# A change to a kernel

A Trainium2 kernel in raw Bass. Each change is traced through the code before it is run; then its result is given, and at the end why.

## The inputs

From the reference program:

~~~python
D_MODEL = 1024
BATCH = 1
SEQ = 256
DEPTH = 2
HEAD_DIM = 64
N_Q_HEADS = 8
N_KV_HEADS = 2
Q_PER_KV = N_Q_HEADS // N_KV_HEADS
ATTN_WIDTH = N_Q_HEADS * HEAD_DIM
KV_WIDTH = N_KV_HEADS * HEAD_DIM
CONV_WIDTH = D_MODEL - ATTN_WIDTH
MIX_WIDTH = ATTN_WIDTH + CONV_WIDTH
N_MIX_HEADS = MIX_WIDTH // HEAD_DIM
Q_END = ATTN_WIDTH
K_END = Q_END + KV_WIDTH
V_END = K_END + KV_WIDTH
CB_END = V_END + CONV_WIDTH
CC_END = CB_END + CONV_WIDTH
IN_WIDTH = CC_END + CONV_WIDTH
WINDOW = 128
ATTN_BLOCK = 128
ROPE_THETA = 10000.0
CONV_K = 3
D_FF = 3584
N_EXPERTS = 8
TOP_K = 2
MOE_BLOCK = 128
N_DENSE = (DEPTH + 1) // 2
N_MOE = DEPTH // 2
NORM_EPS = 1e-5
NEG_INF = -1e30
MAX_POS_OFFSET = 4096
kernel_name = 'hybrid_swa_sink_shortconv_moe_trunk'
_drawn_inputs = setup_inputs
def setup_inputs(seed: int = 0) -> dict:
    key = jax.random.key(seed)
    ks = jax.random.split(key, 18)
    f32 = jnp.float32
    nrm = lambda k, shape, scale: jax.random.normal(k, shape, f32) * scale
    x = jax.random.normal(ks[0], (BATCH, SEQ, D_MODEL), f32)
    offset = jax.random.randint(ks[1], (BATCH,), 0, MAX_POS_OFFSET, dtype=jnp.int32)
    positions = offset[:, None] + jnp.arange(SEQ, dtype=jnp.int32)[None, :]
    return {
        'x': x,
        'positions': positions,
        'attn_norm_w': 1.0 + nrm(ks[2], (DEPTH, D_MODEL), 0.02),
        'w_in': nrm(ks[3], (DEPTH, D_MODEL, IN_WIDTH), D_MODEL ** -0.5),
        'attn_sinks': nrm(ks[4], (DEPTH, N_Q_HEADS), 0.5),
        'conv_w': nrm(ks[5], (DEPTH, CONV_K, CONV_WIDTH), CONV_K ** -0.5),
        'head_norm_w': 1.0 + nrm(ks[6], (DEPTH, MIX_WIDTH), 0.02),
        'w_out': nrm(ks[7], (DEPTH, MIX_WIDTH, D_MODEL), MIX_WIDTH ** -0.5),
        'ffn_norm_w': 1.0 + nrm(ks[8], (DEPTH, D_MODEL), 0.02),
        'dense_w_gate': nrm(ks[9], (N_DENSE, D_MODEL, D_FF), D_MODEL ** -0.5),
        'dense_w_up': nrm(ks[10], (N_DENSE, D_MODEL, D_FF), D_MODEL ** -0.5),
        'dense_w_down': nrm(ks[11], (N_DENSE, D_FF, D_MODEL), D_FF ** -0.5),
        'router_w': nrm(ks[12], (N_MOE, D_MODEL, N_EXPERTS), D_MODEL ** -0.5),
        'moe_w_gate': nrm(ks[13], (N_MOE, N_EXPERTS, D_MODEL, D_FF), D_MODEL ** -0.5),
        'moe_w_up': nrm(ks[14], (N_MOE, N_EXPERTS, D_MODEL, D_FF), D_MODEL ** -0.5),
        'moe_w_down': nrm(ks[15], (N_MOE, N_EXPERTS, D_FF, D_MODEL), D_FF ** -0.5),
        'final_norm_w': 1.0 + nrm(ks[16], (D_MODEL,), 0.02),
    }
def setup_inputs(seed=0):
    import zlib
    import numpy as np
    out = dict(_drawn_inputs(seed))
    spreads = {}
    factors = {'attn_sinks': 22.439, 'final_norm_w': 8.157}
    for name, (base, spread) in spreads.items():
        noise = np.random.default_rng([zlib.crc32(name.encode()), seed]).standard_normal(out[name].shape)
        drawn = base * np.exp(spread * noise) if base else spread * noise
        out[name] = __import__('jax').numpy.asarray(drawn.astype(out[name].dtype))
    for name, factor in factors.items():
        out[name] = (out[name] * factor).astype(out[name].dtype)
    return out
~~~

## The kernel

This version passes the check below. Parts that the changes do not touch are left out, as marked.

~~~python
from contextlib import ExitStack
import numpy as np
import concourse.bass as bass
from concourse import mybir
F32 = mybir.dt.float32
F32R = mybir.dt.float32r
BF16 = mybir.dt.bfloat16
I32 = mybir.dt.int32
U32 = mybir.dt.uint32
ALU = mybir.AluOpType
ACT = mybir.ActivationFunctionType
AX = mybir.AxisListType.X
P = 128
HEAD = 64
N_Q, N_KV = 8, 2
# ... lines 16 to 31 left out
def trunk(nc, x, positions, attn_norm_w, w_in, attn_sinks, conv_w, head_norm_w, w_out, ffn_norm_w,
          dense_w_gate, dense_w_up, dense_w_down, router_w, moe_w_gate, moe_w_up, moe_w_down,
          final_norm_w, out):
    _, S, D = x.shape
    L = w_in.shape[0]
    IN = w_in.shape[2]
    F = dense_w_gate.shape[2]
    E = moe_w_gate.shape[1]
    T = S // P
    K = D // P
    AW = N_Q * HEAD
    CW = D - AW
    K0, V0 = AW, AW + N_KV * HEAD
    B0, C0, H0 = V0 + N_KV * HEAD, V0 + N_KV * HEAD + CW, V0 + N_KV * HEAD + 2 * CW
    NH = D // HEAD
    CH = 512
    STEPS = F // CH
    HALF = HEAD // 2
    assert T == 2 and K == 8 and F % CH == 0 and L == 2 and IN == 4 * CH + CH // 2
    IN_UNITS = 9
    MIX_UNITS = IN_UNITS + 4
    FFN_UNITS = 6 * STEPS
    SMALL = T + 2
    MIX = [0, MIX_UNITS + FFN_UNITS]
    FFN = [MIX_UNITS, 2 * MIX_UNITS + FFN_UNITS]
    with ExitStack() as ctx:
        def sb(name, shape, dt=F32, at=ctx):
            return at.enter_context(nc.sbuf_tensor(name, shape, dt))
        def sem(name):
            return ctx.enter_context(nc.semaphore(name))
        ps = ctx.enter_context(nc.psum_tensor("ps", [P, 8, CH], F32))
# ... lines 63 to 65 left out
        x_sb = sb("x_sb", [P, T, D])
        xn = sb("xn", [P, T, D])
# ... lines 68 to 73 left out
        w_row = sb("w_row", [P, D])
# ... lines 75 to 86 left out
        rstd = sb("rstd", [P, T])
# ... lines 88 to 104 left out
        before = sb("before", [P, P], BF16)
# ... lines 106 to 126 left out
        proj = sb("proj", [P, T, IN], at=mixer_region)
        k_twice = sb("k_twice", [P, T, N_KV, 2, HEAD], at=mixer_region)
        qT = sb("qT", [P, N_Q // 2, S], at=mixer_region)
        kT = sb("kT", [P, N_KV, S], at=mixer_region)
        sc = [sb("sc0", [P, 2, 4, P], at=mixer_region), sb("sc1", [P, 2, 4, 2 * P], at=mixer_region)]
        pT = sb("pT", [P, 3 * N_Q, P], at=mixer_region)
        u_shift = [sb(f"u_shift{i}", [P, T, CW], at=mixer_region) for i in (1, 2)]
        conv_row = sb("conv_row", [P, CONV_K, CW], at=mixer_region)
# ... lines 135 to 142 left out
        t_hi = sb("t_hi", [P, T, D], F32R)
        t_lo = sb("t_lo", [P, T, D], F32R)
# ... lines 145 to 148 left out
        s_raw = [sem(f"raw_landed{i}") for i in range(RAW)]
        s_hi, s_lo, s_used = sem("hi_written"), sem("lo_written"), sem("unit_used")
        s_x, s_norm_w, s_small, s_wrow, s_conv = sem("x_landed"), sem("norm_w_landed"), sem("small_landed"), sem("w_row_landed"), sem("conv_w_landed")
        s_const = sem("constants_built")
        s_cols, s_colsb = sem("norm_cols_turned"), sem("norm_cols_copied")
        s_ang, s_trig = sem("angles_ready"), sem("sin_cos_ready")
        s_ssq, s_rstd, s_xn, s_diag = (sem("squares_summed"), sem("rstd_ready"), sem("rows_normed"),
# ... lines 156 to 162 stand in the diff
        s_pT, s_pTA, s_pTD = sem("probs_turned"), sem("probsT_copied_by_act"), sem("probsT_copied_by_dve")
        s_o, s_attn = sem("attention_ready"), sem("attention_normed")
        s_u = [sem("conv_input_a"), sem("conv_input_b")]
        s_shift = [sem("shift_landed_a"), sem("shift_landed_b")]
        s_conv_done = [sem("conv_done_a"), sem("conv_done_b")]
        s_silu, s_hid = sem("silu_done"), sem("hidden_ready")
        s_hT, s_hhi, s_hlo = sem("hidden_turned"), sem("hT_hi_written"), sem("hT_lo_written")
        s_y0, s_yhi, s_ylo = sem("y_first_half"), sem("y_hi_written"), sem("y_lo_written")
        s_logitT, s_logitTc = sem("logitsT_ready"), sem("logitsT_copied")
        s_rw, s_logit, s_top, s_e2, s_chosen, s_prefix, s_route = (
            sem("router_split"), sem("logits_ready"), sem("top_found"), sem("gap_exp_done"), sem("chosen_ready"),
            sem("prefix_ready"), sem("routes_ready"))
        s_tok, s_tokhi, s_toklo = sem("tokens_scaled"), sem("tokens_hi"), sem("tokens_lo")
        s_pick, s_gath, s_xhi, s_xlo = sem("pick_built"), sem("tokens_gathered"), sem("xe_hi_written"), sem("xe_lo_written")
        s_pkT, s_pickT, s_scat, s_added = (sem("pick_turned"), sem("pickT_copied"), sem("y_scattered"),
# ... lines 178 to 189 stand in the diff
            u = proj[:, :, C0 + a:C0 + b]
            eng.tensor_tensor(u, u, proj[:, :, H0 + a:H0 + b], ALU.mult).then_inc(s_u[half], 1)
        def conv(eng, link, l, half):
            a, b = half * CW // 2, (half + 1) * CW // 2
            u = proj[:, :, C0 + a:C0 + b]
# ... lines 195 to 197 left out
            eng.wait_ge(s_shift[half], 64 * (l + 1))
            eng.wait_ge(s_conv, 16 * (l + 1))
            eng.tensor_tensor(u2, u2, tap(0), ALU.mult)
            link(eng.tensor_tensor(u1, u1, tap(1), ALU.mult))
            eng.tensor_tensor(u, u, tap(2), ALU.mult)
            link(eng.tensor_tensor(u2, u2, u1, ALU.add))
            link(eng.tensor_tensor(u2, u2, u, ALU.add))
            eng.tensor_tensor(xn[:, :, AW + a:AW + b], proj[:, :, B0 + a:B0 + b], u2,
                              ALU.mult).then_inc(s_conv_done[half], 1)
        def no(u):
            return u[0] + RAW * u[1]
        def load_unit(sp, u, view):
            s, d = u
            if s >= RAW:
                sp.wait_ge(s_lo, no(u) - RAW + 1)
            k = view.shape[1]
            dst = raw[s % RAW][:].rearrange("p (k n) -> p k n", k=k)
            sp.dma_start(dst, view).then_inc(s_raw[s % RAW], 16)
        def split_hi(act, u):
            s, d = u
            act.wait_ge(s_raw[s % RAW], 16 * (s // RAW + 1 + d))
            if s >= SPLIT:
                act.wait_ge(s_used, no(u) - SPLIT + 1)
            act.copy(hi[s % SPLIT][:], raw[s % RAW][:]).then_inc(s_hi, 1)
        def split_lo(dve, u):
            s, d = u
            dve.wait_ge(s_hi, no(u) + 1)
            dve.tensor_tensor(lo[s % SPLIT][:], raw[s % RAW][:], hi[s % SPLIT][:].bitcast(F32),
                              ALU.subtract).then_inc(s_lo, 1)
# ... lines 227 to 229 left out
        def gate_unit(base, c, h, d=0):
            return (base + h, d) if c == 0 else (base + 4 + h, d)
        def up_unit(base, c, h, d=0):
            return (base + 2 + h, d) if c == 0 else (base + 6 + h, d)
        def down_unit(base, h, d=0):
            return (base + 8 + h, d)
        def last_unit(base, h, d=0):
            return (base + FFN_UNITS - 2 + h, d)
# ... lines 238 to 253 stand in the diff
                        load_unit(sp, (MIX[l] + IN_UNITS + 2 * c + h, 0),
                                  src[:, 4 * h:4 * h + 4, c * CH:(c + 1) * CH])
                for half in range(2):
                    sp.wait_ge(s_u[half], l + 1)
                    a, b = half * CW // 2, (half + 1) * CW // 2
                    for i, us in enumerate(u_shift):
                        s = i + 1
                        sp.dma_start(us[s:P, :, a:b], proj[0:P - s, :, C0 + a:C0 + b]).then_inc(s_shift[half], 16)
                        sp.dma_start(us[0:s, 1, a:b], proj[P - s:P, 0, C0 + a:C0 + b]).then_inc(s_shift[half], 16)
            def swiglu(base, gate_w, up_w, down_w, e, d0):
                def gate_up(c, col, d):
                    for h in range(2):
                        load_unit(sp, gate_unit(base, c, h, d), gate_w[:, bass.ds(K * e + 4 * h, 4), bass.ds(col, CH)])
                    for h in range(2):
                        load_unit(sp, up_unit(base, c, h, d), up_w[:, bass.ds(K * e + 4 * h, 4), bass.ds(col, CH)])
                gate_up(0, 0, d0)
                with sp.Fori(1, STEPS) as c:
                    d = d0 + (c - 1)
                    gate_up(1, CH * c, d)
                    for h in range(2):
                        load_unit(sp, down_unit(base, h, d), down_w[:, bass.ds(e * (F // P) + 4 * c - 4 + 2 * h, 2), :])
# ... lines 275 to 280 stand in the diff
                   dense_w_down.rearrange("l (k p) n -> p (l k) n", p=P), 0, 0)
            mixer(1)
            moe = (moe_w_gate.rearrange("l e (k p) n -> p (l e k) n", p=P),
                   moe_w_up.rearrange("l e (k p) n -> p (l e k) n", p=P),
                   moe_w_down.rearrange("l e (k p) n -> p (l e k) n", p=P))
            with sp.Fori(0, E) as e:
                swiglu(FFN[1], *moe, e, STEPS * e)
            sp.wait_ge(s_route, 1)
            passes = sp.value_load(passes_i[0:1, 0:1], min_val=1, max_val=2)
            with sp.If(passes > 1):
                with sp.Fori(0, E) as e:
                    swiglu(FFN[1], *moe, e, STEPS * e + STEPS * E)
            for h in range(2):
                load_unit(sp, (FFN[1] + h, passes * (STEPS * E)), moe[0][:, 4 * h:4 * h + 4, 0:CH])
            for t in range(T):
                sp.wait_ge(s_xn, T * L + t + 1)
                sp.dma_start(out[0, t * P:(t + 1) * P, :], xn[:, t, :]).then_inc(s_out, 16)
            sp.wait_ge(s_out, 16 * T)
        @block.gpsimd
        def _(pool):
            chain = [0]
            def link(ins):
                chain[0] += 1
                ins.then_inc(s_poolc, 1)
                pool.wait_ge(s_poolc, chain[0])
# ... lines 306 to 309 left out
            for i in range(HALF):
                last = pool.memset(freq[:, i:i + 1], float(inv_freq[i]))
            last.then_inc(s_const, 1)
# ... lines 313 to 321 left out
            def rsqrt(i):
                pool.wait_ge(s_ssq, 4 * (i + 1))
                link(pool.tensor_tensor(var[:], ssq[:, :, 0], ssq[:, :, 1], ALU.add))
                link(pool.tensor_scalar(var[:], var[:], 1.0 / D, EPS, ALU.mult, ALU.add))
                pool.tensor_tensor(rstd[:], var[:], half_neg[:], ALU.pow).then_inc(s_rstd, 1)
            for l in range(L):
# ... lines 328 to 338 stand in the diff
            pool.wait_ge(s_wrow, 32)
        @block.scalar
        def _(act):
            issued = [0]
            def ahead(n):
                for u in range(issued[0], n):
                    split_hi(act, (u, 0))
                issued[0] = max(issued[0], n)
# ... lines 347 to 352 left out
            def squares(i, n, added=None):
                for t in range(T):
                    if added is None:
                        act.wait_ge(s_x, 16)
                    else:
                        act.wait_ge(s_added, added + T * n + t + 1)
                    cols = slice(n * CH, (n + 1) * CH)
                    act.activation(xn[:, t, cols], x_sb[:, t, cols], ACT.Square,
                                   accum_out=ssq[:, t, n:n + 1]).then_inc(s_ssq, 1)
            def turn_hi(j, banks):
                for b in banks:
                    act.wait_ge(s_turn, 4 * j + b + 1)
                    for i in range(2):
                        k = 2 * b + i
                        last = act.mul(xT_hi[:, k, :], ps[:, turn_bank(j, b), i * S:(i + 1) * S], norm_col(j, k))
                    last.then_inc(s_thi, 1)
            act.wait_ge(s_cols, 1)
            act.copy(norm_cols[:], ps[:, 0, 0:6 * K]).then_inc(s_colsb, 1)
# ... lines 371 to 385 stand in the diff
                        s = sc[t][:, h % 2, h // 2, :]
                        last = act.activation(s, s, ACT.Exp, bias=neg_m[:, t, h:h + 1],
                                              accum_out=row_sum[:, t, h:h + 1])
                    last.then_inc(s_exp, 1)
                ahead(base + 4)
                act.wait_ge(s_rstd, 2 * l + 1)
# ... lines 392 to 397 left out
                ahead(base + 6)
                copy_out(1)
                ahead(base + 8)
                copy_out(2)
                ahead(base + 9)
                act.wait_ge(s_qkT, l + 1)
                act.mul(qT[:, 0:2, :], ps[:, 4, :], HEAD ** -0.5).then_inc(s_qkA, 1)
                act.copy(kT[:], ps[:, 6, :]).then_inc(s_qkA, 1)
                act.activation(warm[:], half_neg[:], ACT.Exp)
                ahead(base + 10)
# ... lines 408 to 417 left out
                ahead(base + 12)
                act.wait_ge(s_conv_done[0], l + 1)
                act.wait_ge(s_conv_done[1], l + 1)
                act.activation(squared[:, :, AW:D], xn[:, :, AW:D], ACT.Square).then_inc(s_hsq, 1)
                for i, t in enumerate((1, 0)):
                    act.wait_ge(s_attn, T * l + i + 1)
                    act.activation(squared[:, t, 0:AW], xn[:, t, 0:AW], ACT.Square).then_inc(s_hsq, 1)
                turn_hi(3 * l + 1, range(4))
                ahead(base + MIX_UNITS + 1)
                squares(2 * l + 1, 0, 8 * l)
                if l == 0:
                    ahead(base + MIX_UNITS + 2)
                    squares(1, 1, 0)
                    turn_hi(2, range(4))
                else:
# ... lines 433 to 435 left out
                    ahead(base + MIX_UNITS + 2)
            def silu_step(g, u, dense):
                act.wait_ge(s_used, no(u) + 1)
                act.wait_ge(s_hid, g) if not (isinstance(g, int) and g == 0) else None
                if dense:
                    act.activation(silu[:], ps[:, 0:2, :], ACT.Silu).then_inc(s_silu, 1)
                else:
                    act.activation(silu[:, 0:CH], ps[:, 0, :], ACT.Silu).then_inc(s_silu, 1)
            def hidden_hi(base, g, gm, prev_down, dense):
                if dense:
# ... lines 446 to 452 left out
            def swiglu(base, g0, gm0, d0, dense, pick_e=None):
                ustart = issued[0] - base if dense else 2
                for i in range(ustart, 4):
                    split_hi(act, (base + i, d0))
                silu_step(g0, gate_unit(base, 0, 1, d0), dense)
# ... lines 458 to 460 left out
                split_hi(act, (base + 4, d0))
                split_hi(act, (base + 5, d0))
                with act.Fori(1, STEPS) as c:
                    d = d0 + (c - 1)
                    b = base + 4
                    split_hi(act, (b + 2, d))
                    split_hi(act, (b + 3, d))
                    silu_step(g0 + c, gate_unit(base, 1, 1, d), dense)
                    hidden_hi(base, g0 + c - 1, gm0 + c - 1, (b - 1, d), dense)
                    for i in range(4, 8):
                        split_hi(act, (b + i, d))
            mixer(0)
            swiglu(FFN[0], 0, 0, 0, True)
            hidden_hi(FFN[0], STEPS - 1, 0, (FFN[0] + FFN_UNITS - 3, 0), True)
            issued[0] = FFN[0] + FFN_UNITS
            ahead(FFN[0] + FFN_UNITS + 2)
            mixer(1)
            for t in range(T):
                act.wait_ge(s_tok, t + 1)
                act.copy(t_hi[:, t, :], xn[:, t, :]).then_inc(s_tokhi, 1)
# ... lines 481 to 487 left out
            act.wait_ge(s_route, 1)
            passes = act.value_load(passes_i[0:1, 0:1], min_val=1, max_val=2)
            with act.Fori(0, passes * E) as e:
# ... lines 491 to 504 stand in the diff
        def _(dve):
            issued = [0]
            chain = [0]
            def ahead(n):
                for u in range(issued[0], n):
                    split_lo(dve, (u, 0))
                issued[0] = max(issued[0], n)
            def link(ins):
                chain[0] += 1
                ins.then_inc(s_dvec, 1)
                dve.wait_ge(s_dvec, chain[0])
            def wide(ap, n):
                return ap.unsqueeze(1).to_broadcast([P, n, ap.shape[1]])
            def rope_tables():
# ... lines 519 to 521 left out
                for t in range(T):
                    last = dve.tensor_scalar(ang[:, t, :], freq[:], gap[:, t:t + 1], None, ALU.mult)
                link(last)
                magic = 1.5 * 2 ** 23
                link(dve.tensor_scalar(turns[:], ang[:], 1 / TWO_PI, magic, ALU.mult, ALU.add))
                link(dve.tensor_scalar(turns[:], turns[:], magic, None, ALU.subtract))
                link(dve.tensor_scalar(turns_hi[:], turns[:], magic * 4096, None, ALU.add))
                link(dve.tensor_scalar(turns_hi[:], turns_hi[:], magic * 4096, None, ALU.subtract))
                link(dve.tensor_tensor(turns[:], turns[:], turns_hi[:], ALU.subtract))
                for part in parts_of_two_pi(12, 3):
                    for n in (turns_hi, turns):
                        link(dve.scalar_tensor_tensor(ang[:], n[:], -part, ang[:], ALU.mult, ALU.add))
                pi = float(np.nextafter(np.float32(np.pi), np.float32(0)))
                link(dve.tensor_scalar(ang[:], ang[:], pi, -pi, ALU.min, ALU.max))
                link(dve.scalar_tensor_tensor(turns[:], ang[:], -1.0, ang[:], ALU.mult, ALU.max))
                dve.tensor_scalar(turns[:], turns[:], -1.0, float(np.pi / 2), ALU.mult, ALU.add).then_inc(s_ang, 1)
            def turn_lo(j, banks):
                for b in banks:
                    dve.wait_ge(s_thi, 4 * j + b + 1)
                    for i in range(2):
                        k = 2 * b + i
                        last = dve.scalar_tensor_tensor(xT_lo[:, k, :], ps[:, turn_bank(j, b), i * S:(i + 1) * S],
                                                        norm_col(j, k), xT_hi[:, k, :].bitcast(F32),
                                                        ALU.mult, ALU.subtract)
                    last.then_inc(s_tlo, 1)
            def rope(l, t):
                qk = proj[:, t, 0:V0]
# ... lines 549 to 551 left out
                dve.tensor_tensor(by_cos.rearrange("p (n d) -> p n d", d=HALF),
                                  qk.rearrange("p (n d) -> p n d", d=HALF), wide(cos[:, t, :], n), ALU.mult)
                link(dve.tensor_tensor(by_sin.rearrange("p (n d) -> p n d", d=HALF),
                                       qk.rearrange("p (n d) -> p n d", d=HALF), wide(sin[:, t, :], n), ALU.mult))
                c, s, q = (a.rearrange("p (h x d) -> p h x d", x=2, d=HALF) for a in (by_cos, by_sin, qk))
                for x, op in ((0, ALU.subtract), (1, ALU.add)):
                    dve.tensor_tensor(q[:, 0:N_Q, x, :], c[:, 0:N_Q, x, :], s[:, 0:N_Q, 1 - x, :], op)
                    for i in range(2):
                        last = dve.tensor_tensor(k_twice[:, t, :, i, x * HALF:(x + 1) * HALF],
                                                 c[:, N_Q:, x, :], s[:, N_Q:, 1 - x, :], op)
                last.then_inc(s_rope, 1)
            def add(bank, n, stride=1):
                for t in range(T):
                    xs = x_sb[:, t, n * CH:(n + 1) * CH]
                    dve.tensor_tensor(xs, ps[:, bank + stride * t, :], xs, ALU.add).then_inc(s_added, 1)
            def head_rsqrt():
                link(dve.tensor_scalar(var_h[:], ssq_h[:], 1.0 / HEAD, EPS, ALU.mult, ALU.add))
                link(dve.tensor_scalar(rstd_h[:].bitcast(I32), var_h[:].bitcast(I32), -0.5, float(0x5f3759df),
                                       ALU.mult, ALU.add))
                for _ in range(3):
                    link(dve.tensor_tensor(newton[:], rstd_h[:], rstd_h[:], ALU.mult))
                    link(dve.scalar_tensor_tensor(newton[:], newton[:], -0.5, var_h[:], ALU.mult, ALU.mult))
                    link(dve.scalar_tensor_tensor(rstd_h[:], newton[:], 1.5, rstd_h[:], ALU.add, ALU.mult))
# ... lines 575 to 580 stand in the diff
                if l == 0:
                    rope_tables()
                ahead(base + 6)
                dve.wait_ge(s_pjo, 4 * l + 2)
                dve.wait_ge(s_trig, 1)
                for t in range(T):
                    if t:
                        dve.wait_ge(s_rope, T * l + t)
                    rope(l, t)
                    ahead(base + 7 + t)
                if l == 0:
                    dve.wait_ge(s_rw, 1)
                    dve.tensor_tensor(router_lo[:], router[:], router_hi[:].bitcast(F32),
                                      ALU.subtract).then_inc(s_rw, 1)
                dve.wait_ge(s_qkT, l + 1)
                dve.tensor_scalar(qT[:, 2:4, :], ps[:, 5, :], HEAD ** -0.5, None, ALU.mult).then_inc(s_qkD, 1)
                ahead(base + 9)
# ... lines 598 to 600 left out
                for i in range(2):
                    dve.wait_ge(s_score, 3 * l + 2 + i)
                    dve.tensor_tensor(sc[1][:, 0, 2 * i:2 * i + 2], ps[:, 4 + i, :], wide(mask[:], 2), ALU.add)
                    last = dve.tensor_tensor(sc[1][:, 1, 2 * i:2 * i + 2], ps[:, 6 + i, :], wide(mask[:], 2),
                                             ALU.add)
                link(last)
                for t in (1, 0):
                    if t == 0:
                        dve.wait_ge(s_masked, l + 1)
                    link(dve.tensor_reduce(smax[:, t, :].rearrange("p (i x) -> p x i", x=2), sc[t][:], AX, ALU.max))
                    link(dve.tensor_tensor(m_sb[:, t, :], smax[:, t, :], sinks[:, l, :], ALU.max))
# ... lines 612 to 624 stand in the diff
                conv(dve, link, l, 1)
                dve.wait_ge(s_exp, 3 * (l + 1))
                dve.wait_ge(s_esink, l + 1)
                link(dve.tensor_tensor(den[:], row_sum[:], sink_e[:], ALU.add))
                link(dve.reciprocal(rden[:], den[:]))
                for i, t in enumerate((1, 0)):
                    dve.wait_ge(s_o, T * l + i + 1)
                    dve.tensor_tensor(xn[:, t, 0:AW].rearrange("p (h d) -> p h d", d=HEAD),
                                      ps[:, t, :].rearrange("p (h d) -> p h d", d=HEAD),
                                      rden[:, t, :].unsqueeze(2).to_broadcast([P, N_Q, HEAD]),
                                      ALU.mult).then_inc(s_attn, 1)
                for i, part in enumerate(((slice(0, T), slice(N_Q, NH)), (1, slice(0, N_Q)), (0, slice(0, N_Q)))):
# ... lines 637 to 643 left out
                    last = dve.tensor_reduce(ssq_h[:, t, heads], sq, AX, ALU.add)
                link(last)
                head_rsqrt()
                for i in range(2):
                    heads = slice(i * N_Q, (i + 1) * N_Q)
                    y = xn[:, :, i * AW:(i + 1) * AW].rearrange("p t (h d) -> p t h d", d=HEAD)
                    dve.tensor_tensor(y, y, rstd_h[:, :, heads].unsqueeze(3).to_broadcast([P, T, N_Q, HEAD]),
                                      ALU.mult).then_inc(s_xn, 1)
                turn_lo(3 * l + 1, range(4))
                for n in range(2):
                    ahead(base + (MIX_UNITS if n == 0 else MIX_UNITS + 2 - l))
# ... lines 655 to 658 left out
                if l == 0:
                    dve.wait_ge(s_rstd, 2)
                    for t in range(T):
                        last = dve.tensor_scalar(diag[:, t, :], ident[:], rstd[:, t:t + 1], None, ALU.mult)
                    last.then_inc(s_diag, 1)
# ... lines 664 to 670 stand in the diff
                if not (isinstance(g, int) and g == 0):
                    dve.wait_ge(s_hlo, g)
                if dense:
                    dve.tensor_tensor(hid[:], ps[:, 2:4, :], silu[:], ALU.mult).then_inc(s_hid, 1)
                else:
                    dve.tensor_tensor(hid[:, 0:CH], ps[:, 2, :], silu[:, 0:CH], ALU.mult).then_inc(s_hid, 1)
            def hidden_lo(g, dense):
                dve.wait_ge(s_hhi, g + 1)
                if dense:
                    dve.tensor_tensor(hT_lo[:], hid[:], hT_hi[:].bitcast(F32), ALU.subtract).then_inc(s_hlo, 1)
                else:
                    dve.tensor_tensor(hT_lo[:, :, 0:P], ps[:, 1, :], hT_hi[:, :, 0:P].bitcast(F32),
                                      ALU.subtract).then_inc(s_hlo, 1)
            def swiglu(base, g0, d0, dense, between=None):
                ustart = issued[0] - base if dense else 2
                for i in range(ustart, 4):
                    split_lo(dve, (base + i, d0))
                split_lo(dve, (base + 4, d0))
                if between:
                    between()
                split_lo(dve, (base + 5, d0))
                hidden(g0, up_unit(base, 0, 1, d0), dense)
                with dve.Fori(1, STEPS) as c:
                    d = d0 + (c - 1)
                    b = base + 4
                    split_lo(dve, (b + 2, d))
                    split_lo(dve, (b + 3, d))
                    hidden_lo(g0 + c - 1, dense)
                    split_lo(dve, (b + 4, d))
                    split_lo(dve, (b + 5, d))
                    hidden(g0 + c, up_unit(base, 1, 1, d), dense)
                    split_lo(dve, (b + 6, d))
                    split_lo(dve, (b + 7, d))
            mixer(0)
            swiglu(FFN[0], 0, 0, True)
            hidden_lo(STEPS - 1, True)
            issued[0] = FFN[0] + FFN_UNITS
            ahead(FFN[0] + FFN_UNITS + 2)
            dve.wait_ge(s_y0, 1)
            add(4, 0, 2)
# ... lines 711 to 724 stand in the diff
            link(last)
            for t in range(T):
                last = dve.max(top[:, t, :], logits[:, t, :])
            link(last)
            for t in range(T):
                last = dve.max_index(top_at[:, t, :], top[:, t, :], logits[:, t, :])
            dve.tensor_tensor(gap[:], top[:, :, 1], top[:, :, 0], ALU.subtract).then_inc(s_top, 1)
            link(last)
            link(dve.tensor_copy(top_f[:], top_at[:, :, 0:2]))
            for t in range(T):
                dve.tensor_scalar(first[:, t, :], expert_no[:], top_f[:, t, 0:1], None, ALU.is_equal)
                last = dve.tensor_scalar(second[:, t, :], expert_no[:], top_f[:, t, 1:2], None, ALU.is_equal)
# ... lines 737 to 742 stand in the diff
            link(dve.tensor_tensor(rank1[:], rank1[:], chosen[:], ALU.mult))
            dve.tensor_scalar(rank[:, :, E:2 * E], rank1[:], -1.0 - P, None, ALU.add)
            link(dve.tensor_scalar(rank[:, :, 0:E], rank1[:], -1.0, None, ALU.add))
            def build_pick(e):
                for t in range(T):
                    last = dve.tensor_scalar(pick[:, t, :], slot_no[:], rank[:, t, bass.ds(e, 1)], None, ALU.is_equal)
                last.then_inc(s_pick, 1)
            def gathered_lo(e):
                for i, b in enumerate((7, 6)):
                    dve.wait_ge(s_xhi, 2 * e + i + 1)
# ... lines 753 to 762 stand in the diff
            dve.wait_ge(s_e2, 1)
            link(dve.tensor_scalar(one_e2[:], e2[:], 1.0, None, ALU.add))
            link(dve.reciprocal(gates[:, :, 0], one_e2[:]))
            link(dve.tensor_tensor(gates[:, :, 1], gates[:, :, 0], e2[:], ALU.mult))
            for t in range(T):
                last = dve.tensor_scalar(gate[:, t, 0:E], first[:, t, :], gates[:, t, 0:1], None, ALU.mult)
            link(last)
            for t in range(T):
                last = dve.scalar_tensor_tensor(gate[:, t, 0:E], second[:, t, :], gates[:, t, 1:2],
                                                gate[:, t, 0:E], ALU.mult, ALU.add)
            link(last)
# ... lines 774 to 776 left out
            with dve.Fori(0, passes * E) as e:
                def next_pick():
                    dve.wait_ge(s_pkT, e + 1)
                    build_pick(e + 1)
# ... lines 781 to 792 stand in the diff
                        i = T * h + t
                        dve.wait_ge(s_scat, 4 * e + i + 1)
                        xs = x_sb[:, t, h * CH:(h + 1) * CH]
                        dve.scalar_tensor_tensor(xs, ps[:, SCATTER[i], :], gate[:, t, bass.ds(e, 1)], xs,
                                                 ALU.mult, ALU.add).then_inc(s_added, 1)
            dve.wait_ge(s_rstd, 5)
            dve.wait_ge(s_wrow, 32)
            for t in range(T):
                dve.scalar_tensor_tensor(xn[:, t, :], x_sb[:, t, :], rstd[:, t:t + 1], w_row[:],
                                         ALU.mult, ALU.mult).then_inc(s_xn, 1)
        @block.tensor
        def _(pe):
# ... lines 805 to 810 left out
            def turn(j, half):
                kind = j % 3
                if j:
                    pe.wait_ge(s_tlo, 4 * j)
                if kind == 1:
                    pe.wait_ge(s_xn, T * (j // 3) + half + 1)
                elif j == 2:
                    pe.wait_ge(s_diag, 1)
                elif j:
                    pe.wait_ge(s_added, (4 if j == 3 else 8) + T * (half + 1))
                for k in range(4 * half, 4 * half + 4):
                    for t in range(T):
                        o = ps[:, turn_bank(j, k // 2), (k % 2) * S + t * P:(k % 2) * S + (t + 1) * P]
                        cols = slice(k * P, (k + 1) * P)
                        if j == 2:
                            mm = pe.matmul(o, x_sb[:, t, cols], diag[:, t, :], start=True, stop=True)
                        else:
                            mm = pe.transpose(o, (xn if kind == 1 else x_sb)[:, t, cols], ident[:])
                    if k % 2:
                        mm.then_inc(s_turn, 1)
            def rows_product(j, u, k0, nk, banks, first, last):
                ready(u)
                pe.wait_ge(s_tlo, 4 * j + (k0 + nk) // 2)
                uh, ul = halves(u, nk)
                for t in range(T):
                    for k in range(nk):
                        a = slice(t * P, (t + 1) * P)
                        mm = three(ps[:, banks[t], 0:uh.shape[2]], xT_hi[:, k0 + k, a], xT_lo[:, k0 + k, a],
                                   uh[:, k], ul[:, k], first and k == 0, last and k == nk - 1)
                mm.then_inc(s_used, 1)
            def mixer(l):
                base = MIX[l]
                if l == 0:
                    pe.wait_ge(s_x, 16)
                for half in range(2):
                    turn(3 * l, half)
                def chunk(c, h):
                    banks = [2 * (c % 2) + t for t in range(T)]
                    if h == 0 and c in (2, 3):
                        pe.wait_ge(s_pjo, 4 * l + c - 1)
# ... lines 851 to 858 left out
                for t in range(T):
                    pe.wait_ge(s_rope, T * l + t + 1)
                    for i in range(4):
                        pe.transpose(ps[:, 4 + i // 2, (i % 2) * S + t * P:(i % 2) * S + (t + 1) * P],
                                     proj[:, t, i * P:(i + 1) * P], ident[:])
# ... lines 864 to 870 left out
                pe.wait_ge(s_pjo, 4 * l + 3)
# ... lines 872 to 885 left out
                pe.wait_ge(s_pjo, 4 * l + 4)
                for g in range(6):
                    t = 1 if g < 4 else 0
                    if g % 4 == 0:
                        pe.wait_ge(s_exp, 3 * l + 3 - t)
                    for m in range(4):
                        n = PT_AT[g] - N_Q * t + m
                        h, kt = n // (t + 1), n % (t + 1)
# ... lines 894 to 900 stand in the diff
                    for h in range(N_Q):
                        for kt in range(t + 1):
                            v = proj[:, kt, V0 + h // 4 * HEAD:V0 + (h // 4 + 1) * HEAD]
                            mm = pe.matmul(ps[:, t, h * HEAD:(h + 1) * HEAD],
                                           pT[:, N_Q * t + h * (t + 1) + kt, :], v, start=kt == 0, stop=kt == t)
                    mm.then_inc(s_o, 1)
                for half in range(2):
                    turn(3 * l + 1, half)
# ... lines 909 to 929 left out
            def dense_down(u, h, start, stop):
                ready(u)
                uh, ul = halves(u, 2)
                for n in range(2):
                    for t in range(T):
                        for i in range(2):
                            a = hT_hi[:, 2 * h + i, t * P:(t + 1) * P], hT_lo[:, 2 * h + i, t * P:(t + 1) * P]
                            w = slice(n * CH, (n + 1) * CH)
# ... lines 938 to 950 left out
            def expert_down(u, h, start, stop):
                ready(u)
                uh, ul = halves(u, 2)
                for n in range(2):
                    for i in range(2):
                        w = slice(n * CH, (n + 1) * CH)
# ... lines 957 to 964 left out
                    mm = pe.transpose(ps[:, 1, j * P:(j + 1) * P], hid[:, j * P:(j + 1) * P], ident[:])
                mm.then_inc(s_hT, 1)
            def step(base, c, g, d, dense, start_down=None, pick_e=None):
                half = dense_half if dense else expert_half
# ... lines 969 to 974 stand in the diff
                    for t in range(T):
                        mm = pe.transpose(ps[:, 7, t * P:(t + 1) * P], pick[:, t, :].bitcast(F32), ident[:])
                    mm.then_inc(s_pkT, 1)
                if c and not dense:
# ... lines 979 to 981 left out
                half(up_unit(base, c, 0, d), 0, 2)
                half(up_unit(base, c, 1, d), 1, 2)
                if c:
                    down = dense_down if dense else expert_down
# ... lines 986 to 988 left out
            def swiglu(base, g0, d0, dense, pick_e=None):
                step(base, 0, g0, d0, dense, pick_e=pick_e)
                step(base, 1, g0 + 1, d0, dense, True)
                with pe.Fori(2, STEPS) as c:
                    step(base, 2, g0 + c, d0 + (c - 1), dense, False)
            pe.wait_ge(s_const, 1)
            pe.wait_ge(s_norm_w, 16 * 3)
# ... lines 996 to 1002 stand in the diff
            dense_down(last_unit(FFN[0], 1), 1, False, True)
            mixer(1)
            pe.wait_ge(s_rw, 2)
            for k in range(K):
                pe.wait_ge(s_tlo, 20 + k // 2 + 1)
# ... lines 1008 to 1021 left out
            def gather(e):
                pe.wait_ge(s_pick, e + 1)
                for i, b in enumerate((7, 6)):
                    for k in range(4):
                        cols = slice((4 * i + k) * P, (4 * i + k + 1) * P)
                        for t in range(T):
                            pe.matmul(ps[:, b, k * P:(k + 1) * P], t_hi[:, t, cols], pick[:, t, :],
                                      start=t == 0, stop=False)
                            mm = pe.matmul(ps[:, b, k * P:(k + 1) * P], t_lo[:, t, cols], pick[:, t, :],
                                           start=False, stop=t == T - 1)
                    mm.then_inc(s_gath, 1)
            pe.wait_ge(s_toklo, T)
# ... lines 1034 to 1036 left out
            with pe.Fori(0, passes * E) as e:
                pe.wait_ge(s_xlo, 2 * e + 2)
                swiglu(FFN[1], STEPS + STEPS * e, STEPS * e, False, e)
                turn_hidden(STEPS + STEPS * e + STEPS - 1)
                pe.wait_ge(s_pickT, e + 1)
                gather(e + 1)
                pe.wait_ge(s_hlo, STEPS + STEPS * e + STEPS)
                expert_down(last_unit(FFN[1], 0, STEPS * e), 0, False, True)
                expert_down(last_unit(FFN[1], 1, STEPS * e), 1, False, True)
                for h in range(2):
                    pe.wait_ge(s_ylo, 2 * e + h + 1)
                    for t in range(T):
# ... lines 1049 to 1051 left out
                        cols = slice(h * CH, (h + 1) * CH)
# ... lines 1053 to 1055 left out
_INS = ["x", "positions", "attn_norm_w", "w_in", "attn_sinks", "conv_w", "head_norm_w", "w_out", "ffn_norm_w",
# ... lines 1057 to 1071 left out
~~~

## The check

Each version is built for the chip and then run in the instruction-level simulator with its race detector on. The run must end, and the outputs must be finite and agree with the reference within bounds. A version can fail by a data race, a semaphore race, a deadlock, NaN or inf, wrong values, a read of memory that it has not written, or a refusal by the build. The simulator fills memory that was never written with NaN and refuses most reads of bytes that still belong to an earlier tile.

## Change 1, to the kernel above

~~~diff
--- before.py
+++ after.py
@@ -156,7 +156,7 @@
                                        sem("diag_rstd_ready"))
         s_hsq = sem("head_squares_ready")
         s_turn, s_thi, s_tlo = sem("rows_turned"), sem("xT_hi_written"), sem("xT_lo_written")
-        s_pjo, s_rope = sem("proj_copied"), sem("rope_done")
+        s_pjo, s_last, s_rope = sem("proj_copied"), sem("last_chunk_copied"), sem("rope_done")
         s_qkT, s_qkA, s_qkD = sem("qk_turned"), sem("qk_copied_by_act"), sem("qk_copied_by_dve")
         s_score, s_masked, s_negm, s_exp, s_esink = (sem("scores_ready"), sem("scores_masked"), sem("max_ready"),
                                                      sem("exp_done"), sem("sink_exp_done"))
@@ -178,12 +178,13 @@
                                            sem("residual_added"))
         s_out = sem("out_stored")
         s_dvec, s_poolc = sem("dve_chain"), sem("pool_chain")
+        CHUNK = [(0, CH), (CH, CH), (C0, CH), (H0, CH), (2 * CH, C0 - 2 * CH)]
         def turn_bank(j, b):
             return b if j == 3 else 4 + b
         def norm_col(j, k):
             c = K * (L * (j % 3) + j // 3) + k
             return norm_cols[:, c:c + 1]
-        def conv_input(eng, link, l, half):
+        def conv_input(eng, l, half):
             a, b = half * CW // 2, (half + 1) * CW // 2
             for i, us in enumerate(u_shift):
                 eng.memset(us[0:i + 1, 0, a:b], 0.0)
@@ -238,16 +239,16 @@
         block = ctx.enter_context(nc.Block())
         @block.sync
         def _(sp):
-            sp.dma_start(x_sb[:], x.rearrange("a (t p) d -> p (a t) d", p=P)).then_inc(s_x, 16)
             for i, w in enumerate((attn_norm_w, head_norm_w, ffn_norm_w)):
                 sp.dma_start(norm_rows[L * K * i:L * K * (i + 1), :],
                              w.rearrange("l (k p) -> (l k) p", p=P)).then_inc(s_norm_w, 16)
             def mixer(l):
                 src = w_in[l].rearrange("(k p) n -> p k n", p=P)
                 for c in range(4):
-                    for h in range(2):
-                        load_unit(sp, (MIX[l] + 2 * c + h, 0), src[:, 4 * h:4 * h + 4, c * CH:(c + 1) * CH])
-                load_unit(sp, (MIX[l] + 8, 0), src[:, :, 4 * CH:IN])
+                    for h in range(1 if l == c == 0 else 0, 2):
+                        load_unit(sp, (MIX[l] + 2 * c + h, 0),
+                                  src[:, 4 * h:4 * h + 4, CHUNK[c][0]:CHUNK[c][0] + CH])
+                load_unit(sp, (MIX[l] + 8, 0), src[:, :, CHUNK[4][0]:sum(CHUNK[4])])
                 src = w_out[l].rearrange("(k p) n -> p k n", p=P)
                 for c in range(2):
                     for h in range(2):
@@ -275,6 +276,8 @@
                 for h in range(2):
                     load_unit(sp, last_unit(base, h, d0),
                               down_w[:, bass.ds(e * (F // P) + F // P - 4 + 2 * h, 2), :])
+            load_unit(sp, (0, 0), w_in[0].rearrange("(k p) n -> p k n", p=P)[:, 0:4, 0:CH])
+            sp.dma_start(x_sb[:], x.rearrange("a (t p) d -> p (a t) d", p=P)).then_inc(s_x, 16)
             mixer(0)
             swiglu(FFN[0], dense_w_gate.rearrange("l (k p) n -> p (l k) n", p=P),
                    dense_w_up.rearrange("l (k p) n -> p (l k) n", p=P),
@@ -328,11 +331,16 @@
                 rsqrt(2 * l)
                 pool.dma_start(conv_row[:], conv_w[l].unsqueeze(0).partition_broadcast(P)).then_inc(s_conv, 16)
                 pool.wait_ge(s_pjo, 4 * l + 4)
-                conv_input(pool, link, l, 0)
+                conv_input(pool, l, 0)
                 conv(pool, link, l, 0)
                 if l == 0:
                     pool.dma_start(w_row[:], ffn_norm_w[L - 1:L, :].partition_broadcast(P)).then_inc(s_wrow, 16)
                 rsqrt(2 * l + 1)
+            pool.wait_ge(s_rstd, 4)
+            pool.wait_ge(s_wrow, 16)
+            for t in range(T):
+                link(pool.tensor_scalar(xn[:, t, :], x_sb[:, t, :], rstd[:, t:t + 1], None, ALU.mult))
+                pool.tensor_tensor(xn[:, t, :], xn[:, t, :], w_row[:], ALU.mult).then_inc(s_tok, 1)
             pool.wait_ge(s_tok, T)
             pool.dma_start(w_row[:], final_norm_w.unsqueeze(0).partition_broadcast(P)).then_inc(s_wrow, 16)
             rsqrt(4)
@@ -371,15 +379,16 @@
             act.wait_ge(s_colsb, 1)
             def mixer(l):
                 base = MIX[l]
+                ahead(base + 1)
                 turn_hi(3 * l, range(4))
-                ahead(base + 1)
                 for n in range(2):
                     squares(2 * l, n, 4 if l else None)
                 ahead(base + 3)
                 def copy_out(c):
                     act.wait_ge(s_used, base + 2 * c + 2)
+                    at = CHUNK[c][0]
                     for t in range(T):
-                        last = act.mul(proj[:, t, c * CH:(c + 1) * CH], ps[:, 2 * (c % 2) + t, :], rstd[:, t:t + 1])
+                        last = act.mul(proj[:, t, at:at + CH], ps[:, 2 * (c % 2) + t, :], rstd[:, t:t + 1])
                     last.then_inc(s_pjo, 1)
                 def exps(t, heads):
                     for h in heads:
@@ -491,14 +500,14 @@
                 swiglu(FFN[1], STEPS + STEPS * e, STEPS * e, STEPS * e, False, e)
                 hidden_hi(FFN[1], 0, STEPS * e + STEPS - 1, None, False)
                 gathered_hi(e + 1)
-                for i in range(2):
-                    split_hi(act, (FFN[1] + FFN_UNITS + i, STEPS * e))
+                split_hi(act, (FFN[1] + FFN_UNITS, STEPS * e))
                 for h in range(2):
                     if h == 0:
                         act.wait_ge(s_y0, e + 2)
                     else:
                         act.wait_ge(s_used, no(last_unit(FFN[1], 1, STEPS * e)) + 1)
                     act.copy(y_hi[:, h * CH:(h + 1) * CH], ps[:, 4 + h, :]).then_inc(s_yhi, 1)
+                split_hi(act, (FFN[1] + FFN_UNITS + 1, STEPS * e))
             for n in range(2):
                 squares(4, n, passes * (4 * E) + 8)
         @block.vector
@@ -575,6 +584,7 @@
             def mixer(l):
                 base = MIX[l]
                 if l == 0:
+                    ahead(1)
                     dve.wait_ge(s_colsb, 1)
                 turn_lo(3 * l, range(4))
                 ahead(base + 3)
@@ -612,13 +622,15 @@
                     link(dve.tensor_scalar(neg_m[:, t, :], m_sb[:, t, :], -1.0, None, ALU.mult))
                     dve.tensor_tensor(sink_d[:, t, :], sinks[:, l, :], neg_m[:, t, :], ALU.add).then_inc(s_negm, 1)
                 ahead(base + 10)
+                dve.wait_ge(s_pjo, 4 * l + 4)
+                conv_input(dve, l, 1)
                 dve.wait_ge(s_used, base + IN_UNITS)
+                at, width = CHUNK[4]
                 for t in range(T):
-                    last = dve.tensor_scalar(proj[:, t, 4 * CH:IN], ps[:, t, 0:IN - 4 * CH], rstd[:, t:t + 1], None,
+                    last = dve.tensor_scalar(proj[:, t, at:at + width], ps[:, t, 0:width], rstd[:, t:t + 1], None,
                                              ALU.mult)
-                link(last)
-                dve.wait_ge(s_pjo, 4 * l + 4)
-                conv_input(dve, link, l, 1)
+                last.then_inc(s_last, 1)
+                dve.wait_ge(s_last, l + 1)
                 for g in range(1, 6, 2):
                     dve.wait_ge(s_pT, 6 * l + g + 1)
                     dve.tensor_copy(pT[:, PT_AT[g]:PT_AT[g] + 4, :], ps[:, PT_BANK[g], :]).then_inc(s_pTD, 1)
@@ -664,7 +676,6 @@
                     turn_lo(2, range(4))
                 else:
                     turn_lo(5, range(2, 4))
-                    ahead(base + MIX_UNITS + 2)
             def hidden(g, u, dense):
                 dve.wait_ge(s_used, no(u) + 1)
                 dve.wait_ge(s_silu, g + 1)
@@ -711,14 +722,14 @@
             dve.wait_ge(s_used, FFN[0] + FFN_UNITS)
             add(5, 1, 2)
             mixer(1)
-            dve.wait_ge(s_rstd, 4)
-            dve.wait_ge(s_wrow, 16)
-            for t in range(T):
-                dve.scalar_tensor_tensor(xn[:, t, :], x_sb[:, t, :], rstd[:, t:t + 1], w_row[:],
-                                         ALU.mult, ALU.mult).then_inc(s_tok, 1)
+            def token_lo(t):
+                dve.wait_ge(s_tokhi, t + 1)
+                dve.tensor_tensor(t_lo[:, t, :], xn[:, t, :], t_hi[:, t, :].bitcast(F32),
+                                  ALU.subtract).then_inc(s_toklo, 1)
             dve.wait_ge(s_logitT, 1)
             dve.tensor_copy(logitsT[:], ps[0:E, 0, 0:S]).then_inc(s_logitTc, 1)
             dve.wait_ge(s_logit, 1)
+            dve.wait_ge(s_rstd, 4)
             for t in range(T):
                 last = dve.tensor_scalar(logits[:, t, :], ps[:, 2, t * E:(t + 1) * E], rstd[:, t:t + 1], None,
                                          ALU.mult)
@@ -737,6 +748,7 @@
             link(last)
             link(dve.tensor_tensor(chosen[:], first[:], second[:], ALU.add))
             dve.tensor_copy(chosen_b[:], chosen[:]).then_inc(s_chosen, 1)
+            token_lo(0)
             dve.memset(rank[:], -1.0)
             dve.wait_ge(s_prefix, 1)
             link(dve.tensor_scalar(rank1[:], ps[:, 1, 0:T * E].rearrange("p (t e) -> p t e", t=T), 1.0, None, ALU.add))
@@ -753,10 +765,8 @@
                     dve.tensor_tensor(xT_lo[:, 4 * i:4 * i + 4, 0:P], ps[:, b, :],
                                       xT_hi[:, 4 * i:4 * i + 4, 0:P].bitcast(F32), ALU.subtract).then_inc(s_xlo, 1)
             build_pick(0)
-            for t in range(T):
-                dve.wait_ge(s_tokhi, t + 1)
-                dve.tensor_tensor(t_lo[:, t, :], xn[:, t, :], t_hi[:, t, :].bitcast(F32),
-                                  ALU.subtract).then_inc(s_toklo, 1)
+            token_lo(1)
+            ahead(FFN[1] + 2)
             link(dve.tensor_reduce(count[:], ps[:, 1, T * E:(T + 1) * E], AX, ALU.max))
             link(dve.tensor_scalar(passes_i[:], count[:], float(P), 1.0, ALU.is_gt, ALU.add))
             dve.memset(count[:], 0.0).then_inc(s_route, 1)
@@ -781,12 +791,12 @@
                 swiglu(FFN[1], STEPS + STEPS * e, STEPS * e, False, next_pick)
                 hidden_lo(STEPS + STEPS * e + STEPS - 1, False)
                 gathered_lo(e + 1)
-                for i in range(2):
-                    split_lo(dve, (FFN[1] + FFN_UNITS + i, STEPS * e))
+                split_lo(dve, (FFN[1] + FFN_UNITS, STEPS * e))
                 for h in range(2):
                     dve.wait_ge(s_yhi, 2 * e + h + 1)
                     dve.tensor_tensor(y_lo[:, h * CH:(h + 1) * CH], ps[:, 4 + h, :],
                                       y_hi[:, h * CH:(h + 1) * CH].bitcast(F32), ALU.subtract).then_inc(s_ylo, 1)
+                split_lo(dve, (FFN[1] + FFN_UNITS + 1, STEPS * e))
                 dve.wait_ge(s_added, 4 * e + 12)
                 for h in range(2):
                     for t in range(T):
@@ -894,7 +904,7 @@
                         mm = pe.transpose(ps[:, PT_BANK[g], m * P:(m + 1) * P],
                                           sc[t][:, h % 2, h // 2, kt * P:(kt + 1) * P], ident[:])
                     mm.then_inc(s_pT, 1)
-                pe.wait_ge(s_u[1], l + 1)
+                pe.wait_ge(s_last, l + 1)
                 for i, t in enumerate((1, 0)):
                     pe.wait_ge(s_pTA, 3 * l + 2 + i)
                     pe.wait_ge(s_pTD, 3 * l + 2 + i)
@@ -969,6 +979,8 @@
                 if not (isinstance(g, int) and g == 0):
                     pe.wait_ge(s_silu, g)
                 half(gate_unit(base, c, 0, d), 0, 0)
+                if dense and c == 0:
+                    pe.wait_ge(s_tlo, 12)
                 half(gate_unit(base, c, 1, d), 1, 0)
                 if pick_e is not None:
                     pe.wait_ge(s_added, 4 * pick_e + 12)
@@ -996,7 +1008,7 @@
             pe.transpose(ps[:, 0, 0:6 * K], norm_rows[:], ident[0:6 * K, 0:6 * K]).then_inc(s_cols, 1)
             pe.wait_ge(s_colsb, 1)
             mixer(0)
-            pe.wait_ge(s_tlo, 12)
+            pe.wait_ge(s_tlo, 10)
             swiglu(FFN[0], 0, 0, True)
             pe.wait_ge(s_hlo, STEPS)
             dense_down(last_unit(FFN[0], 0), 0, False, True)
~~~

### Trace

1. The hunks in order.
 - New semaphore `s_last`.
 - `CHUNK` table of column ranges; `conv_input` loses its `link` argument.
 - SP: norm rows first, then unit 0, then `x`; `mixer` loads columns by `CHUNK`.
 - Pool: new signature; the token scaling (`xn`, `rstd`, `w_row`, `s_tok`) arrives here.
 - ACT: `ahead(base + 1)` before `turn_hi`; `copy_out` writes at `CHUNK[c][0]`; second look-ahead split of the expert loop after the `y_hi` copies.
 - DVE: `ahead(1)` at the start; `conv_input` before the last chunk's copy, `s_last` in place of `link`; `ahead(base + MIX_UNITS + 2)` removed; token scaling removed; `token_lo` split in two; `ahead(FFN[1] + 2)` added; second split after `y_lo`.
 - PE: waits `s_last` instead of `s_u[1]`; `s_tlo` wait of 12 becomes 10, with 12 inside `step`.

2. Chunk arithmetic. AW=512, V0=640, B0=768, CW=512, C0=1280, H0=1792, IN=2304. `CHUNK` gives 0..512, 512..1024, 1280..1792, 1792..2304 and (1024, 256), whose end by `sum(CHUNK[4])` is 1280. Every column is covered once. Load slices and proj destinations use the same table, and PE works by unit number with widths 512 and 256, as before. `rope` reads 0..640 and waits `s_pjo` 4l+2, that is chunks 0 and 1. V (640..768) is in chunk 1 as well. This closes.

3. Does the conv still see its inputs? `conv_input` of half h multiplies C and H columns, chunks 2 and 3, and both engines wait `s_pjo` 4l+4. Pool's half 0 reads B at 768..1024, in chunk 1. DVE's half 1 reads B at 1024..1280, chunk 4, which DVE itself writes; its last copy does `then_inc(s_last, 1)` and `dve.wait_ge(s_last, l + 1)` follows before `conv(dve, link, l, 1)`. The Trainium skill (VectorE page) warns that program order does not make a same-engine read-after-write safe; this wait supplies the order.

4. Did dropping `link` from `conv_input` remove a needed wait? The printed body runs two memsets and one `tensor_tensor` and never calls `link`. The memsets touch rows 0..i of block 0; the shift DMAs write the other rows. `conv` reads them after `s_shift` reaches 64*(l+1), four DMAs of 16 issued after `s_u`, whose increment is on the instruction behind the memsets. No wait disappeared.

5. Does the new DVE order deadlock? DVE now needs `s_pjo` 4l+4 before `s_used` base+9. ACT's `copy_out(3)` waits for units base+6 and base+7, which PE finishes before chunk 4. `s_negm`, which ACT's exps need, is incremented ahead of this point. ACT lines 408 to 417 are left out. The old code already needed `s_pjo` 4l+4 at nearly this place, and the only DVE work that changed sides is the copy of chunk 4, on which the printed ACT lines do not wait. PE's chunk 4 needs `s_lo` base+9, given by `ahead(base + 9)` earlier. No printed edge closes a cycle.

6. PE overwrites banks 0 and 1 with the attention product. The last DVE reader of those banks is the chunk-4 copy for t=0 and t=1. `s_last` is incremented by the t=1 copy, and VectorE's queue is strict FIFO. `pe.wait_ge(s_last, l + 1)` covers both; V itself is under `s_pjo` 4l+4. The weaker wait is enough.

7. Start-up. SP loads unit 0 once: `range(1 if l == c == 0 else 0, 2)` is range(1, 2) only for l=c=0. `s_raw[0]` therefore keeps its counts. ACT's `ahead(1)` comes after `s_colsb`; DVE's `ahead(1)` waits `s_hi` 1 from it. ACT got there through PE's transpose, which needs only constants and norm rows, neither from DVE's later work as printed. PE waits `s_x` in `mixer(0)` and ACT in `squares`. At l=1 `issued[0]` is already MIX[1]+2, so the moved call is empty.

8. Dense FFN with `s_tlo` 10. Turn j=2 gives counts 9..12, two k per count. At 10, k 0..3 of `xT_lo` (and `xT_hi`, which it follows) are ready. The first gate half is h=0, weight rows 0..3; the body of `dense_half` is left out, but its argument 0 selects that half as the unit's load does. Then 12 is awaited before h=1. Could gate banks 0 and 1 clash with DVE still turning? `turn_bank(2, b)` is 4+b, so the pending reads are in banks 6 and 7. The residual adds precede `turn_lo(2)` on the DVE queue, so `s_tlo` 10 follows them. Unit 13's lo half comes from `ahead(base + MIX_UNITS + 2 - l)` before that. This closes.

9. Tokens on Pool. Are the operands legal? `xn`, `x_sb`, `rstd`, `w_row` are all SBUF, so the PSUM ban is not met; `tensor_scalar` and `tensor_tensor` are already used on Pool, the new thing being a float32 [P, 1] scalar operand. The Trainium skill does not state a prohibition, and the scalar is one value per partition at the tensor's own dtype. `rsqrt(3)` raises `s_rstd` to 4 and Pool waits 4. It had waited `s_ssq` 16, so ACT's squares, which wrote `xn` as scratch after `s_added`, are finished and `x_sb` is final. The in-place second op follows a `link` wait. `w_row` landed by `s_wrow` 16.

10. Consumers of the tokens. ACT waits `s_tok` t+1 and writes `t_hi`; DVE's `token_lo(t)` waits `s_tokhi` t+1, so Pool's write of `xn` reaches DVE through ACT. The `w_row` reload waits `s_tok` T=2, behind both reads. DVE's scatter adds to `x_sb` come after `s_toklo`, `s_pick`, gather and `s_scat`, so after Pool's reads. `rsqrt(4)` rewrites `rstd` only after `squares(4, ...)`, long after DVE's logits, which now wait `s_rstd` 4 themselves. The next scratch write of `xn` is there too.

11. Does `token_lo(0)` before `s_prefix` block? ACT copies both tokens immediately after `mixer(1)`, before its later work, and Pool needs nothing from the routing part. DVE increments `s_chosen` before `token_lo(0)`. PE's `s_toklo` wait is printed just before gather, after lines 1008 to 1021, which are left out; as before, both increments follow the prefix wait or come earlier. No cycle.

12. Removed and added look-ahead. In `mixer(1)` DVE's n=1 call reaches MIX_UNITS+1, unit 68. `ahead(FFN[1] + 2)` then does unit 69, before `s_route`. ACT's hi of 69 is at the end of its `mixer(1)`, ahead of the tokens. Expert `swiglu` starts at 2, so units 0 and 1 are each split once. SP's load of relative unit 7 waits for that split and simply waits longer.

13. Expert loop, e=0, a middle e and the last. The last weight units are relative 40 and 41, split in trip c=6 (base+11 with d=5). Six units per step make RAW 6, so base+42 and base+43 are the next expert's first two. Order is now hi 42, y_hi 0, y_hi 1, hi 43 on ACT and lo 42, y_lo 0, y_lo 1, lo 43 on DVE; `s_hi` and `s_lo` counts stay in unit order. `s_y0` and the `s_used` of unit 41 need nothing from 43. PE's scatter waits `s_ylo`, before lo 43. DVE then waits `s_added` and `s_scat`, both reachable. On the last trip SP's final two loads feed 42 and 43. This closes, with y_hi still guarded by `s_y0` e+2, which is behind the previous scatter in PE order.

14. Weighing. No race, missing count or cycle was found. The riskiest new access is Pool's write of `xn`, over ACT's scratch and before `t_hi`; `pool.wait_ge(s_rstd, 4)`, resting on `s_ssq` 16, closes it, and the PE's early bank write is closed by `pe.wait_ge(s_last, l + 1)`. What remains is the Pool scalar operand and the ACT lines not printed. The forecast is a pass.

Verdict before the run: it passes the check (chance of passing: 85 in 100).

### Result

The version passed the check.

## Why change 1 passed

A near version failed with a data race:

~~~text
RaceCondition: Single-core race (core 0)
READ(rstd) without proper synchronization with prior op WRITE(rstd) which is Pool instruction #80, but this READ is only synchronized with Pool instructions through #77.
Prior Instruction I-587 :  PL TensorTensor wait:S[pool_chain]>=19 out=[dt.float32@rstd_set:[[2, 128], [1, 2]]] in=[dt.float32@var_set:[[2, 128], [1, 2]], dt.float32@half_neg_set:[[2, 128], [1, 2]]] op=AluOpType.pow  update:S[rstd_ready]++1
[cut]
~~~

From that version to this one:

~~~diff
--- before.py
+++ after.py
@@ -730,4 +730,5 @@
             dve.tensor_copy(logitsT[:], ps[0:E, 0, 0:S]).then_inc(s_logitTc, 1)
             dve.wait_ge(s_logit, 1)
+            dve.wait_ge(s_rstd, 4)
             for t in range(T):
                 last = dve.tensor_scalar(logits[:, t, :], ps[:, 2, t * E:(t + 1) * E], rstd[:, t:t + 1], None,
~~~

The easiest place to break was the token scaling that left DVE. The old block opened with `dve.wait_ge(s_rstd, 4)`, and besides its own reads that wait also protected DVE's later read of `rstd[:, t:t + 1]` in the logits. Once the block runs on Pool, `pool.wait_ge(s_rstd, 4)` orders only Pool. DVE keeps `dve.wait_ge(s_logit, 1)`, which does not order it after Pool's write of `rstd`. The added `dve.wait_ge(s_rstd, 4)` before the logits restores the order: `rsqrt(3)` ends in the `pow` whose `then_inc(s_rstd, 1)` brings the count to 4.

The near version lacks just that line. Its message names the write: a Pool `pow` into `rstd_set`, instruction #80, updating `rstd_ready`, with the reader synchronized only through #77. `rsqrt` issues two linked instructions and then the `pow`, so a gap of three fits one whole `rsqrt`. The message does not print the reader; it is likely the logits `tensor_scalar`, since that is where the added line stands.

The deciding rule, from the message: a read must be synchronized with the write it follows. The architecture page agrees that engines synchronize only through semaphores. The other half of the move holds through `s_tok`: Pool increments it after its write of `xn`, and ACT waits on it before copying. A chip run is not run.

The trace in hindsight. The forecast was right. No step that the verdict rests on is false; step 6 only misnames the `s_last` wait as weaker, since in the new order DVE increments `s_last` behind `s_u[1]`, and `s_u[1]` would no longer cover the chunk-4 copy. Steps 9 and 10 decided it: `rsqrt(3)` waits for 16 on `s_ssq` and raises `s_rstd` to 4, and step 10 notes that the logits "now wait s_rstd 4 themselves". That line was mentioned there only in passing, where the step argued that `rsqrt(4)` does not overwrite `rstd` too early; that it is what puts the logits read after `rsqrt(3)`, once the moved block took the old wait away, was not spelled out. Step 14 named a different access as riskiest, Pool's write of `xn`. The pass settles, for this check, the doubt about Pool's [P, 1] scalar operand. Steps 5, 8 and 11 leaned on left-out ACT and PE lines.

To carry over. When a block moves to another engine, look for later reads on the old engine that relied on the block's waits, here `rstd` in the logits, and check that each still has its own wait.
